# A change to a kernel

A Trainium2 kernel in raw Bass. Each change is traced through the code before it is run; then its result is given, and at the end why.

## The inputs

From the reference program:

~~~python
D_MODEL = 1024
BATCH = 1
SEQ = 256
DEPTH = 1
D_MIX = 2 * D_MODEL
EPS = 1e-6
NEG_INF = -1e30
ATT_WIDTH = D_MIX // 4
ATT_HEAD_DIM = 64
ATT_HEADS = ATT_WIDTH // ATT_HEAD_DIM
MOBA_BLOCK = 256
MOBA_TOPK = 3
MOBA_Q_CHUNK = 32
SSM_WIDTH = D_MIX // 2
SSM_HEAD_DIM = 64
SSM_HEADS = SSM_WIDTH // SSM_HEAD_DIM
SSM_GROUPS = 2
SSM_STATE = 128
SSM_CONV = 4
SSM_CHUNK = 128
SSM_CONV_DIM = SSM_WIDTH + 2 * SSM_GROUPS * SSM_STATE
MLSTM_WIDTH = D_MIX // 4
MLSTM_HEAD_DIM = 128
MLSTM_HEADS = MLSTM_WIDTH // MLSTM_HEAD_DIM
MLSTM_CONV = 4
MLSTM_CHUNK = 128
FFN_HIDDEN = 11 * D_MODEL // 4
FFN_CONV = 3
PROJ_SIZES = (ATT_WIDTH, ATT_WIDTH, ATT_WIDTH,
              SSM_WIDTH, SSM_CONV_DIM, SSM_HEADS,
              2 * MLSTM_WIDTH, MLSTM_WIDTH, MLSTM_WIDTH,
              MLSTM_HEADS, MLSTM_HEADS)
P_IN = sum(PROJ_SIZES)
kernel_name = "hybrid_moba_ssd_mlstm_convglu"
~~~

The reference program's inputs, by name, type and shape:

~~~text
x: float32 [1, 256, 1024]
norm1_w: float32 [1, 1024]
w_in: float32 [1, 1024, 6168]
q_norm_w: float32 [1, 64]
k_norm_w: float32 [1, 64]
ssm_conv_w: float32 [1, 4, 1536]
ssm_conv_b: float32 [1, 1536]
ssm_dt_bias: float32 [1, 16]
ssm_a_log: float32 [1, 16]
ssm_d: float32 [1, 16]
ssm_norm_w: float32 [1, 1024]
mlstm_conv_w: float32 [1, 4, 1024]
mlstm_conv_b: float32 [1, 1024]
mlstm_i_bias: float32 [1, 4]
mlstm_f_bias: float32 [1, 4]
mlstm_norm_w: float32 [1, 512]
w_out: float32 [1, 2048, 1024]
norm2_w: float32 [1, 1024]
ffn_w_up: float32 [1, 1024, 5632]
ffn_conv_w: float32 [1, 3, 2816]
ffn_conv_b: float32 [1, 2816]
ffn_w_down: float32 [1, 2816, 1024]
~~~

## The kernel

This version passes the check below. Parts that the changes do not touch are left out, as marked.

~~~python
from contextlib import ExitStack
import concourse.bass as bass
from concourse import mybir
F32 = mybir.dt.float32
F32R = mybir.dt.float32r
ACT = mybir.ActivationFunctionType
ALU = mybir.AluOpType
AX = mybir.AxisListType
P = 128
EPS = 1e-6
NEG = -1e30
def columns(D, SH):
# ... lines 13 to 25 left out
def build(nc, A, out):
    _, T, D = A["x"].shape
# ... lines 28 to 36 left out
    FC = FH // P
# ... lines 38 to 52 left out
    with ExitStack() as ctx:
# ... lines 54 to 67 left out
        mixT_lo = sb("mixT_lo", [P, 8, T], F32R)
        xn = sb("xn", [P, NT, D])
        yT = xn[:, :, :].rearrange("p a n -> p (a n)").rearrange("p (c t) -> p c t", c=KD)
        stat = sb("stat", [P, 40])
        par = sb("par", [P, P + 4 * FC + 2 + 4 + KD])
        ident = sb("ident", [P, P])
        cmask = sb("cmask", [P, 384])
        ones = sb("ones", [P, P])
        gr = sb("gr", [P, 2, T])
        rbc = sb("rbc", [P, T])
        rdiag = sb("rdiag", [P, NT, P])
        expa = sb("expa", [16, 1])
        ld = sb("ld", [16, T])
        mrow = sb("mrow", [4, T])
        mstart = sb("mstart", [4, 1])
        cols = sb("cols", [P, 6 * 16 + 5 * 4])
        sums = sb("sums", [P, AH, 8])
        sums2 = sb("sums2", [P, 2, NT * AH])
        vaug = sb("vaug", [P, NT, MH, VA])
        mqkT = sb("mqkT", [P, 8, T])
        acc = sb("acc", [P, 2, 2, T])
        junk = acc[:, :, :, :].rearrange("p a b t -> p (a b t)")
        xbcT = sb("xbcT", [P, 12, T])
        qkT = xbcT
        v_att = xbcT[:, 8:12, :].rearrange("p c t -> p (c t)").rearrange("p (c n) -> p c n", c=NT)
        so_b = sb("so_b", [P, 1024])
        so = so_b[:, :].rearrange("p (c n) -> p c n", c=NT)
        seg_b = sb("seg_b", [P, 2048])
        seg = seg_b[:, :].rearrange("p (a h c l) -> p a c h l", a=2, c=NT, h=4)
        w24 = seg_b[:, 2 * P:2 * P + KD * 68].rearrange("p (k n) -> p k n", k=KD)
        xdt_b = sb("xdt_b", [P, 2048])
# ... lines 99 to 108 stand in the diff
        ktok = xw_b[:, 0:512].rearrange("p (h e) -> p h e", h=MH)
        Cst = xw_b[:, 512:512 + MH * VA].rearrange("p (h e) -> p h e", h=MH)
        EL = xw_b[:, 0:1024].rearrange("p (c l) -> p c l", c=KD)
        Wm_b = sb("Wm_b", [P, NT * MH * VA])
        Wm = Wm_b[:, 0:1024].rearrange("p (h c t) -> p h c t", h=MH, c=NT)
        w24hi, w24lo = (m[:, :, :].rearrange("p c t -> p (c t)")[:, 0:KD * 68].rearrange("p (k n) -> p k n", k=KD)
                        for m in (mixT_hi, mixT_lo))
        nu = Wm_b[:, :].rearrange("p (c h e) -> p c h e", c=NT, h=MH)
        st_b = sb("st_b", [P, 1024])
        Sst = st_b[:, :].rearrange("p (g n) -> p g n", g=NG)
        sw = st_b[:, :].rearrange("p (c h t) -> p c h t", c=NT, h=MH)
        low = st_b[:, :].rearrange("p (h j t) -> p h j t", h=2, j=2)
        gv = mqkT[:, 0:4, :].rearrange("p (h j) t -> p h j t", h=2)
        cb_b = sb("cb_b", [P, 512])
        cbT = cb_b[:, :].rearrange("p (g c l) -> p g c l", g=NG, c=NT)
        glu = cb_b[:, :].rearrange("p (i t) -> p i t", i=2)
        pr = [cb_b[:, 0:384], xw_b[:, 0:384], sz_b[:, 1024:1408], sz_b[:, 1536:1920], seg_b[:, 0:384],
              cb_b[:, 0:384], xw_b[:, 0:384], seg_b[:, 384:768]]
        btok = sb("btok", [P, NG, P])
        gT_hi = mixT_hi[:, 0:4, :].rearrange("p (a i) t -> p a i t", a=2)
        gT_lo = mixT_lo[:, 0:4, :].rearrange("p (a i) t -> p a i t", a=2)
        pj = [ctx.enter_context(nc.psum_tensor(f"pj{i}", [P, 1024], F32)) for i in range(2)]
        mx = [ctx.enter_context(nc.psum_tensor(f"mx{i}", [P, 1024], F32)) for i in range(2)]
        bank = [mx[0][:, 0:512], mx[0][:, 512:1024], mx[1][:, 0:512], mx[1][:, 512:1024]]
        def turned_home(c):
            return bank[c][:, 0:T] if c < 4 else pj[1][:, (c - 4) * T:(c - 3) * T]
        four_low, four = (m[:, :].rearrange("p (b x) -> p b x", b=2)[:, :, 0:2 * VA]
                          .rearrange("p b (h e) -> p b h e", e=VA)[:, :, :, 0:P + 1] for m in mx)
        def home2(c):
            return bank[c % 4][:, c // 4 * T:(c // 4 + 1) * T]
        y_home = (bank[2], bank[1], bank[2], bank[3])
        def four_of(ap):
            return ap.rearrange("p (b h) e -> p b h e", b=2)[:, :, :, 0:P + 1]
        C_DT, C_LD, C_DTE = (0, 16), (32, 48), 80
        C_G, C_ENM, C_WI = (96, 100), (104, 108), 112
# ... lines 144 to 148 left out
        names = """x_in0 x_in1 par_in w24_in consts wdma0 wdma1 wdma2 hi_done lo_done lo_pool unit_done
            w0_in0 w0_in1 w0_in2 w0_first w0_hi w0_lo w1_hi w1_lo ssq0_left ssq0_right ssq1_left ssq1_right root_inv diag0 diag1 rt1 xn_first xn_second hT_ps hi_T lo_T w24_hi w24_lo small_ps
            rows_abs rows_e rows_v rows_l expa_r rows_mx rows_kept mb_spread ldb_even ldb_odd rows_ex rows_sc cols_ps cols_ready
# ... lines 152 to 186 left out
        def score_home(h):
            return pj[0][:, h * 512:h * 512 + 384] if h < 2 else bank[h % 2 if h < 4 else h - 4][:, 0:384]
        def turned_p(h):
            return bank[(2, 3, 0, 1)[h % 4]][:, 0:384]
        def out_home(r):
            return bank[3 - r % 2][:, 0:T]
# ... lines 193 to 206 left out
        def ffn_steps(eng, step):
            step(0, 0, first=True)
            with eng.Fori(0, (FJ - 3) // 2) as m:
                step(m * 2 + 1, 1)
                step(m * 2 + 2, 0)
            step(FJ - 2, (FJ - 2) % 2, last=True)
        def lo_ready(eng, u):
# ... lines 214 to 217 left out
            elif isinstance(u, int) and u in POOL_UNITS:
                eng.wait_ge(s.lo_pool, POOL_UNITS.index(u) + 1)
# ... lines 220 to 226 left out
        def _(sp):
# ... lines 228 to 230 left out
            def keep_rows():
                sp.wait_ge(s.rows_mx, 1)
                sp.dma_start(ld_rows.ap().rearrange("o (r t) -> (o r) t", t=T), ld[:, :]).then_inc(s.rows_kept, 16)
                sp.dma_start(m_rows_d.ap().rearrange("o (r t) -> (o r) t", t=T), mrow[:, :]).then_inc(s.rows_kept, 16)
# ... lines 235 to 254 left out
            sp.dma_start(w24, A["w24"].rearrange("p (k n) -> p k n", k=KD)).then_inc(s.w24_in, 16)
            for u in range(1, U_OUT):
                slot_free(u)
                sp.dma_start(wraw[:, u % NR, :], in_unit(u)).then_inc(wdma[u % NR], 16)
                if u == 1:
                    sp.dma_start(par[:, :], A["par"][:, :]).then_inc(s.par_in, 16)
                for job, args in rows_jobs.get(u, []):
                    job(*args)
            for i in range(len(OUT_PAIRS)):
                slot_free(U_OUT + i)
                sp.dma_start(wraw[:, (U_OUT + i) % NR, :], out_unit(i)).then_inc(wdma[(U_OUT + i) % NR], 16)
            def load_up(u, slot, j, half):
                slot_free(u)
                sp.dma_start(wraw[:, slot, :], up_unit(j, half)).then_inc(wdma[slot], 16)
            def load_down(u, slot, j):
                slot_free(u)
                sp.dma_start(wraw[:, slot, :], down_unit(j)).then_inc(wdma[slot], 16)
            for half in range(2):
                load_up(U_FFN + half, (U_FFN + half) % NR, 0, half)
            for half in range(2):
                load_up(step_unit(0, half), step_slot(half), 1, half)
            load_down(step_unit(0, 2), step_slot(2), 0)
            with sp.Fori(0, FJ - 2) as m:
                for half in range(2):
                    load_up(step_unit(m + 1, half), step_slot(half), m + 2, half)
                load_down(step_unit(m + 1, 2), step_slot(2), m + 1)
            load_down(step_unit(FJ - 1, 0), step_slot(0), FJ - 1)
            sp.wait_ge(s.res_ready, 2)
            sp.dma_start(out[0, 0:P, :], x_sb[:, 0, :]).then_inc(s.out_done, 16)
            for k in (2, 3, 4):
                t, at, n = TAIL[k]
# ... lines 286 to 292 stand in the diff
            def const(ins):
                n[0] += 1
                ins.then_inc(s.consts, 1)
                pool.wait_ge(s.consts, n[0])
            const(pool.memset(ones[:, :], 1.0))
            const(pool.memset(x_pad[:, :, D:D + 1], (EPS * D) ** 0.5))
            const(pool.memset(ident[:, :], 0.0))
            const(pool.affine_select(out=ident[:, :], in_=ident[:, :], compare_op=ALU.not_equal, fill=1.0, base=0,
                                     pattern=[[-1, P]], channel_multiplier=1))
            const(pool.memset(vaug[:, :, :, P:VA], 1.0))
            const(pool.memset(cmask[:, :], 0.0))
            const(pool.affine_select(out=cmask[:, 0:P], in_=cmask[:, 0:P], compare_op=ALU.is_ge, fill=NEG, base=0,
                                     pattern=[[-1, P]], channel_multiplier=1))
# ... lines 306 to 311 stand in the diff
            pool.wait_ge(s.w24_hi, 1)
            pool.wait_ge(s.w0_lo, 4)
            nc.gpsimd.tensor_tensor(w24lo, w24, w24hi.bitcast(F32), ALU.subtract).then_inc(s.w24_lo, 1)
            def split(u):
                pool.wait_ge(s.hi_done, hi_count(u))
                nc.gpsimd.tensor_tensor(wlo[:, u % NR, :], wraw[:, u % NR, :], whi[:, u % NR, :].bitcast(F32),
# ... lines 318 to 325 stand in the diff
            pool.wait_ge(s.w_exp, MH * NT)
            wv = Wm_b[:, 0:1024].rearrange("p (a t) -> p a t", t=P)
            pool.affine_select(out=wv, in_=wv, compare_op=ALU.is_ge, fill=0.0, base=0,
                               pattern=[[0, MH * NT], [1, P]], channel_multiplier=-1).then_inc(s.w_sel, 1)
            for u in POOL_UNITS:
                if 10 <= u < 13:
                    split(u)
            for j in range(4):
                pool.wait_ge(s.seg_exp, 4 * NT * (j + 1))
                gv = seg_b[:, (j % 2) * 1024:(j % 2 + 1) * 1024].rearrange("p (a l) -> p a l", l=P)
                pool.affine_select(out=gv, in_=gv, compare_op=ALU.is_ge, fill=0.0, base=0,
                                   pattern=[[0, 8], [1, P]], channel_multiplier=-1).then_inc(s.seg_masked, 1)
            for u in POOL_UNITS:
                if u >= 13:
                    split(u)
        @block.scalar
        def _(act):
            def split(u, slot=None, count=None):
                if slot is None:
                    slot, count = u % NR, landed(u)
                act.wait_ge(wdma[slot], count)
                if not isinstance(u, int) or u >= NR:
                    act.wait_ge(s.unit_done, u - NR + 1)
                nc.scalar.copy(whi[:, slot, :], wraw[:, slot, :]).then_inc(s.hi_done, 1)
            def row_norm(ready, ssq, ms, rt, col, between=None):
                for t in range(NT):
                    if t and between:
                        split(between)
                    act.wait_ge(*ready[t])
                    nc.scalar.activation(junk, x_sb[:, t, :], ACT.Square,
                                         accum_out=stat[:, col + t:col + t + 1]).then_inc(ssq, 1)
                    act.wait_ge(ms, t + 1)
                    r = stat[:, col + 2 + t:col + 3 + t]
                    nc.scalar.activation(r, r, ACT.Sqrt).then_inc(rt, 1)
            def transposed_hi(ps_sem, hi_sem, dst, pcol, banks, only=None):
                for b in range(banks) if only is None else [only]:
                    act.wait_ge(ps_sem, b + 1)
                    for i in range(2):
                        c = 2 * b + i
                        nc.scalar.activation(dst[:, c, :], bank[b][:, i * T:(i + 1) * T], ACT.Copy,
                                             scale=par[:, pcol + c:pcol + c + 1]).then_inc(hi_sem, 1)
# ... lines 367 to 371 left out
            def conv_low(u):
                act.wait_ge(s.unit_done, u + 1)
                if u >= 4:
                    act.wait_ge(s.conv_sum, u - 3)
                nc.scalar.copy(conv_half(u), part_of(conv_home(u), 1)).then_inc(s.conv_low, 1)
            def conv_base(g, b):
                if g:
                    act.wait_ge(s.conv_sum, 2 * g + b - 1)
                    act.wait_ge(s.conv_act, 2 * g + b - 1)
                else:
                    group_computed(g)
                for i in range(2):
                    w, bias = conv_params(g, b, i, 3)
                    nc.scalar.activation(acc[:, b, i, :], conv_block(g, b, i), ACT.Identity,
                                         bias=par[:, bias:bias + 1], scale=par[:, w:w + 1]).then_inc(s.conv_base, 1)
            def conv_act(g, b):
                act.wait_ge(s.conv_done, 2 * g + b + 1)
                c = (g - 3 if g >= 3 else g) * 4 + 2 * b
                nc.scalar.activation((mqkT if g >= 3 else xbcT)[:, c:c + 2, :], acc[:, b, :, :], ACT.Silu).then_inc(s.conv_act, 1)
            def rows_table():
                nc.scalar.preload_act_table_set("natural_log_exp_and_others")
            def silu_table():
                nc.scalar.preload_act_table(ACT.Silu)
            def rows_softplus():
                act.wait_ge(s.par_in, 16)
                act.wait_ge(s.rows_abs, 1)
                nc.scalar.activation(r_e, r_e, ACT.Exp, scale=-1.0).then_inc(s.rows_e, 1)
                nc.scalar.activation(expa[:, :], bias3[0:16, 3:4], ACT.Exp).then_inc(s.expa_r, 1)
                act.wait_ge(s.rows_v, 1)
                nc.scalar.activation(r_l, r_v, ACT.Ln).then_inc(s.rows_l, 1)
# ... lines 402 to 412 stand in the diff
                                             bias=cols[:, C_G[c] + h:C_G[c] + h + 1]).then_inc(s.w_exp, 1)
            def bc_copy():
                act.wait_ge(s.bc_ps, 2)
                nc.scalar.copy(cb_b[:, :], bank[0]).then_inc(s.bc_copied, 1)
                nc.scalar.copy(btok[:, :, :].rearrange("p g n -> p (g n)"), bank[1][:, 0:NG * P]).then_inc(s.bc_copied, 1)
            def st_copy():
                act.wait_ge(s.st_ps, 1)
                nc.scalar.copy(st_b[:, :], mx[1][:, :]).then_inc(s.st_copied, 1)
            def el_exp():
                act.wait_ge(s.el_spread, 32)
                nc.scalar.activation(xw_b[:, 0:1024], xw_b[:, 0:1024], ACT.Exp).then_inc(s.el_ready, 1)
            def seg_exp(j):
                act.wait_ge((s.ldb_even, s.ldb_odd)[j % 2], 16 * (j // 2 + 1))
                for c in range(NT):
                    for h in range(4):
                        nc.scalar.activation(seg[:, j % 2, c, h, :], seg[:, j % 2, c, h, :], ACT.Exp,
                                             bias=cols[:, C_LD[c] + 4 * j + h:C_LD[c] + 4 * j + h + 1]).then_inc(s.seg_exp, 1)
            def mv_copy():
                group_computed(G_MV)
                nc.scalar.copy(vaug[:, :, :, 0:P],
                               pj[G_MV % 2][:, :].rearrange("p (c h d) -> p c h d", c=NT, h=MH)).then_inc(s.mv_ready, 1)
            def cst_copy():
                act.wait_ge(s.cst_ps, 1)
                nc.scalar.copy(four_of(Cst), four_low).then_inc(s.cst_copied, 1)
            def nu0_copy():
                act.wait_ge(s.num0_ps, 1)
                nc.scalar.copy(four_of(nu[:, 0, :, :]), four).then_inc(s.nu_part, 1)
            def qk_square(g):
                group_computed(g)
                nc.scalar.activation(qk_rows[:, g - G_AQ, :], pj[g % 2][:, :], ACT.Square).then_inc(s.qk_sq, 1)
# ... lines 443 to 446 left out
            def qk_evac(i):
                act.wait_ge(s.qkT_ps, i + 1)
                nc.scalar.activation(qkT[:, 4 * i:4 * i + 4, :], mx[0][:, :].rearrange("p (c t) -> p c t", c=4), ACT.Copy,
                                     scale=par[:, p_qn + i:p_qn + i + 1]).then_inc(s.qk_normed, 1)
            def av_copy():
                group_computed(G_AV)
                nc.scalar.copy(v_att, pj[G_AV % 2][:, :].rearrange("p (c n) -> p c n", c=NT)).then_inc(s.av_ready, 1)
# ... lines 454 to 458 left out
            def exp_table():
                nc.scalar.preload_act_table(ACT.Exp)
            def z_low(i):
                act.wait_ge(s.unit_done, U_Z + i + 1)
                nc.scalar.copy(szT[:, 2 * i:2 * i + 2, :], high(i % 2, 1)).then_inc(s.z_low, 1)
# ... lines 464 to 466 left out
            def p_exp(h):
                act.wait_ge(s.p_masked, h + 1)
                for t, (a, b) in enumerate(((0, P), (P, 384))):
                    nc.scalar.activation(pr[h][:, a:b], pr[h][:, a:b], ACT.Exp, scale=SCALE_A,
                                         bias=sums[:, h, 2 + t:3 + t], accum_out=sums[:, h, 4 + t:5 + t]).then_inc(s.p_exp, 1)
            def pT_copy(h):
# ... lines 473 to 475 left out
                nc.scalar.copy(pT[:, h % 4, :], turned_p(h)).then_inc(s.pT_copied, 1)
            def att_hi(r):
                act.wait_ge(s.o_ps, 2 * r + 2)
                nc.scalar.copy(mixT_hi[:, r, :], out_home(r)).then_inc(s.att_hi, 1)
# ... lines 480 to 488 left out
            def y_hi(g):
                for c in range(4 * g, 4 * g + 4):
                    nc.scalar.activation(hT_hi[:, c, :], yT[:, c, :], ACT.Copy, scale=par[:, p_sn + c:p_sn + c + 1]).then_inc(s.ssmT_hi, 1)
# ... lines 492 to 581 left out
            def piece_hi(u, k):
# ... lines 583 to 586 left out
                cs = slice(k * 512, (k + 1) * 512)
                nc.scalar.copy(whi[:, u, cs], wraw[:, u, cs]).then_inc((s.w0_hi, s.w1_hi)[u], 1)
            def h_hi(c):
                act.wait_ge(s.hT_ps, c + 1 if c < 4 else KD)
                nc.scalar.activation(hT_hi[:, c, :], turned_home(c), ACT.Copy, scale=n1[:, c:c + 1]).then_inc(s.hi_T, 1)
            nc.scalar.preload_act_table(ACT.Sqrt)
            act.wait_ge(s.consts, 2)
            def root_of_mean(t, ready, done, other):
# ... lines 595 to 599 left out
                nc.scalar.activation(stat[:, 2 + t:3 + t], stat[:, 4 + t:5 + t], ACT.Sqrt, bias=stat[:, t:t + 1],
                                     scale=1.0 / D).then_inc(s.rt1, 1)
# ... lines 602 to 604 left out
            nc.scalar.activation(rdiag[:, 1, :], ident[:, :], ACT.Copy, scale=stat[:, 3:4]).then_inc(s.diag1, 1)
            nc.scalar.activation(xn[:, 0, D // 2:D], x_sb[:, 0, D // 2:D], ACT.Copy, scale=stat[:, 2:3]).then_inc(s.xn_first, 1)
# ... lines 607 to 615 left out
            nc.scalar.copy(w24hi, w24).then_inc(s.w24_hi, 1)
# ... lines 617 to 626 left out
            def x2_square(half, t):
                act.wait_ge(s.x2_ready, 2 * half + t + 1)
                cs = slice(half * 512, (half + 1) * 512)
                nc.scalar.activation(xn[:, t, cs], x_sb[:, t, cs], ACT.Square,
                                     accum_out=stat[:, 32 + 2 * half + t:33 + 2 * half + t]).then_inc(s.ssq2, 1)
            def x2_hi(half):
                for c in range(4 * half, 4 * half + 4):
# ... lines 634 to 636 left out
                    nc.scalar.activation(hT_hi[:, c, :], home2(c), ACT.Copy, scale=par[:, p_n2 + c:p_n2 + c + 1]).then_inc(s.h2_hi, 1)
# ... lines 638 to 646 left out
            def low_copy(i, h):
                act.wait_ge(s.unit_done, up_count(i, h))
                nc.scalar.copy(low[:, h, :, :], high(h, 1)).then_inc(s.low_copied, 1)
            def gate_base(i, b):
                act.wait_ge(s.gscaled, i + 1)
                for k in range(2):
                    nc.scalar.activation(acc[:, 0, k, :], gr[:, k, :], ACT.Identity,
                                         bias=par[:, bass.ds(i * 2 + (p_fcb + k), 1)],
                                         scale=par[:, bass.ds(i * 2 + (p_fcw + 2 * FC + k), 1)]).then_inc(s.gbase, 1)
            def last_gate(i, b):
                for k in range(2):
# ... lines 658 to 660 left out
                    nc.scalar.activation(acc[:, 0, k, :], gr[:, k, :], ACT.Identity,
                                         bias=par[:, p_fcb + 2 * i + k:p_fcb + 2 * i + k + 1],
                                         scale=par[:, p_fcw + 2 * FC + 2 * i + k:p_fcw + 2 * FC + 2 * i + k + 1]).then_inc(s.gbase, 1)
# ... lines 664 to 668 left out
                    nc.scalar.copy(gT_hi[:, b, k, :], glu[:, k, :]).then_inc(s.ghi, 1)
# ... lines 670 to 674 left out
            def gate_hi(i, b):
                act.wait_ge(s.gprod, i + 1)
                nc.scalar.copy(gT_hi[:, b, :, :], glu).then_inc(s.ghi, 1)
            def step(i, b, first=False, last=False):
# ... lines 679 to 693 left out
            ffn_steps(act, step)
            last_gate(FJ - 1, (FJ - 1) % 2)
        @block.vector
        def _(dve):
# ... lines 698 to 702 left out
                dve.wait_ge(s.vec, n[0])
            def link(ins):
                mark(ins)
                settled()
            def heads(ap, k):
                return ap.unsqueeze(2).to_broadcast([P, ap.shape[1], k])
            def split(u, slot=None):
                if isinstance(u, int) and u in POOL_UNITS:
                    return
                if slot is None:
                    slot = u % NR
                dve.wait_ge(s.hi_done, hi_count(u))
                nc.vector.tensor_tensor(wlo[:, slot, :], wraw[:, slot, :], whi[:, slot, :].bitcast(F32),
                                        ALU.subtract).then_inc(s.lo_done, 1)
            def row_norm(ssq, ms, rt, rows, col, before=None):
                for t in range(NT):
                    if before:
                        before(t)
                    r = stat[:, col + 2 + t:col + 3 + t]
                    dve.wait_ge(ssq, t + 1)
                    nc.vector.tensor_scalar(r, stat[:, col + t:col + t + 1], 1.0 / D, EPS, ALU.mult, ALU.add).then_inc(ms, 1)
                    dve.wait_ge(rt, t + 1)
                    link(nc.vector.reciprocal(r, r))
                    nc.vector.tensor_scalar(xn[:, t, :], x_sb[:, t, :], r, None, ALU.mult).then_inc(rows, 1)
            def transposed_lo(hi_sem, lo_sem, dst_hi, dst_lo, pcol, banks, only=None):
                for b in range(banks) if only is None else [only]:
                    dve.wait_ge(hi_sem, 2 * b + 2)
                    for i in range(2):
                        c = 2 * b + i
                        nc.vector.scalar_tensor_tensor(out=dst_lo[:, c, :], in0=bank[b][:, i * T:(i + 1) * T],
# ... lines 733 to 738 stand in the diff
                mark(nc.vector.tensor_scalar(r_u[0:4, 1, :], r_u[0:4, 1, :], bias3[0:4, 1:2], None, ALU.subtract))
                link(nc.vector.tensor_scalar(r_li, bank[0][64:68, 0:T], bias3[64:68, 2:3], None, ALU.add))
                nc.vector.scalar_tensor_tensor(out=r_e, in0=r_u, scalar=-1.0, in1=r_u, op0=ALU.mult, op1=ALU.max).then_inc(s.rows_abs, 1)
                dve.wait_ge(s.rows_e, 1)
                nc.vector.tensor_scalar(r_v, r_e, 1.0, None, ALU.add).then_inc(s.rows_v, 1)
                dve.wait_ge(s.rows_v, 1)
                link(nc.vector.scalar_tensor_tensor(out=r_e, in0=r_v, scalar=1.0, in1=r_e, op0=ALU.subtract, op1=ALU.subtract))
                dve.wait_ge(s.rows_l, 1)
                link(nc.vector.tensor_tensor(r_l, r_l, r_e, ALU.subtract))
                link(nc.vector.scalar_tensor_tensor(out=r_u, in0=r_u, scalar=0.0, in1=r_l, op0=ALU.max, op1=ALU.add))
            def rows_scans():
                dve.wait_ge(s.expa_r, 1)
                link(nc.vector.tensor_scalar(r_dta, r_u[:, 0, :], expa[:, 0:1], -1.0, ALU.mult, ALU.mult))
                for c in range(NT):
                    q = slice(c * P, (c + 1) * P)
                    mark(nc.vector.tensor_tensor_scan(ld[:, q], ones[0:16, :], r_dta[:, q], 0.0, ALU.mult, ALU.add))
                    mark(nc.vector.tensor_tensor_scan(r_cumf[:, q], ones[0:4, :], r_u[0:4, 1, q], 0.0, ALU.mult, ALU.subtract))
                settled()
                link(nc.vector.tensor_tensor(r_g, r_li, r_cumf, ALU.subtract))
                link(nc.vector.tensor_tensor_scan(mrow[:, 0:P], ones[0:4, :], r_g[:, 0:P], 0.0, ALU.mult, ALU.max))
                link(nc.vector.tensor_tensor(mstart[:, :], r_cumf[:, P - 1:P], mrow[:, P - 1:P], ALU.add))
                link(nc.vector.tensor_tensor_scan(mrow[:, P:T], ones[0:4, :], r_g[:, P:T], mstart[:, 0:1], ALU.mult, ALU.max))
# ... lines 761 to 769 stand in the diff
                nc.vector.tensor_tensor(hi, hi, conv_half(u), ALU.add).then_inc(s.conv_sum, 1)
            def conv_taps(g, b):
                dve.wait_ge(s.conv_base, 4 * g + 2 * b + 2)
                for back in (1, 2, 3):
                    for i in range(2):
                        c = (g - 3 if g >= 3 else g) * 4 + 2 * b + i
                        w = (p_mcw + 8 * (3 - back) if g >= 3 else p_scw + 12 * (3 - back)) + c
                        ins = nc.vector.scalar_tensor_tensor(out=acc[:, b, i, back:T], in0=conv_block(g, b, i)[:, 0:T - back],
                                                             scalar=par[:, w:w + 1], in1=acc[:, b, i, back:T],
                                                             op0=ALU.mult, op1=ALU.add)
                        if back == 3 and i == 1:
                            ins.then_inc(s.conv_done, 1)
                        else:
                            mark(ins)
# ... lines 784 to 790 stand in the diff
                def of(ap):
                    return ap.rearrange("p (h d) -> p h d", h=8)
                if c == 0:
                    nc.vector.tensor_tensor(of(xw_b[:, cs]), ps, heads(cols[:, C_DTE + 8 * half:C_DTE + 8 * half + 8], 64), ALU.mult)
                d = C_DT[c] + 8 * half
                nc.vector.tensor_tensor(of(xdt[:, c, cs]), ps, heads(cols[:, d:d + 8], 64), ALU.mult).then_inc(s.xs_done, 1)
            def skip(g):
                dve.wait_ge(s.conv_act, 2 * g + 2)
                for c in range(4 * g, 4 * g + 4):
                    mark(nc.vector.tensor_scalar(yT[:, c, :], xbcT[:, c, :], par[:, p_D + c:p_D + c + 1], None, ALU.mult))
            def inter_evac():
                dve.wait_ge(s.inter_ps, 1)
                dve.wait_ge(s.el_ready, 1)
                for g in range(NG):
                    el = EL[:, 4 * g:4 * g + 4, :]
                    nc.vector.tensor_tensor(el, bank[2 + g].rearrange("p (c l) -> p c l", c=4), el, ALU.mult).then_inc(s.inter_read, 1)
                dve.wait_ge(s.inter_read, NG)
                settled()
                nc.vector.tensor_tensor(yT[:, :, P:T], yT[:, :, P:T], EL, ALU.add).then_inc(s.inter_done, 1)
            def mt(j):
                dve.wait_ge(s.seg_masked, j + 1)
                dve.wait_ge(s.bc_copied, 2)
                for c in range(NT):
                    cb = cbT[:, j // 2, c, :].unsqueeze(1).to_broadcast([P, 4, P])
                    nc.vector.tensor_tensor(seg[:, j % 2, c, :, :], seg[:, j % 2, c, :, :], cb, ALU.mult).then_inc(s.mt_ready, 1)
            def y_add(j):
                dve.wait_ge(s.y_ps, j + 1)
                if j == 0:
                    dve.wait_ge(s.inter_done, 1)
                yv = yT[:, 2 * j:2 * j + 2, :]
                nc.vector.tensor_tensor(yv, yv, y_home[j].rearrange("p (c t) -> p c t", c=2), ALU.add).then_inc(s.y_added, 1)
            def ktok_evac():
# ... lines 823 to 826 left out
                nc.vector.scalar_tensor_tensor(out=ktok, in0=bank[0].rearrange("p (h e) -> p h e", h=MH), scalar=SCALE_M,
                                               in1=w, op0=ALU.mult, op1=ALU.mult).then_inc(s.ktok_ready, 1)
            def sw_evac(c):
                dve.wait_ge(s.sc_ps, c + 1)
                nc.vector.scalar_tensor_tensor(out=sw[:, c, :, :], in0=bank[3].rearrange("p (h t) -> p h t", h=MH),
                                               scalar=SCALE_M, in1=Wm[:, :, c, :], op0=ALU.mult, op1=ALU.mult).then_inc(s.sw_ready, 1)
            def int1_evac():
                dve.wait_ge(s.int1_ps, 1)
                wi = cols[:, C_WI:C_WI + 4].rearrange("p (b h) -> p b h", b=2).unsqueeze(3).to_broadcast([P, 2, 2, P + 1])
# ... lines 836 to 841 left out
            def m_rows(c):
# ... lines 843 to 846 left out
                link(nc.vector.tensor_tensor(den, den, cols[:, C_ENM[c]:C_ENM[c] + 4], ALU.max))
# ... lines 848 to 886 left out
            def p_scale(h):
                dve.wait_ge(s.p_exp, 2 * h + 2)
                link(nc.vector.reciprocal(sums[:, h, 6:8], sums[:, h, 4:6]))
                for t, (a, b) in enumerate(((0, P), (P, 384))):
# ... lines 891 to 915 left out
            def y_ms():
                dve.wait_ge(s.yg_ssq, 1)
                nc.vector.tensor_scalar(stat[:, 20:24], bank[0][:, 0:4], 1.0 / GC, EPS, ALU.mult, ALU.add).then_inc(s.yg_ms, 1)
# ... lines 919 to 1019 left out
            def piece_lo(u, k):
                cs = slice(k * 512, (k + 1) * 512)
# ... lines 1022 to 1031 left out
            right = slice(D // 2, D)
# ... lines 1033 to 1039 left out
            dve.wait_ge(s.consts, 4)
# ... lines 1041 to 1063 left out
            def add_mix(half, t):
# ... lines 1065 to 1068 left out
                cs = slice(half * 512, (half + 1) * 512)
# ... lines 1070 to 1095 left out
            nc.vector.tensor_copy(rbc[:, :], bank[3][:, 0:T]).then_inc(s.rbc_ready, 1)
# ... lines 1097 to 1127 left out
            def step(i, b, first=False, last=False):
# ... lines 1129 to 1145 left out
            ffn_steps(dve, step)
# ... lines 1147 to 1165 left out
            def add_out(src, k):
                t, at, n = TAIL[k]
                rows = x_sb[:, t, at:at + n]
                return nc.vector.scalar_tensor_tensor(out=rows, in0=src, scalar=stat[:, 38 + t:39 + t], in1=rows, op0=ALU.mult, op1=ALU.add)
# ... lines 1170 to 1178 left out
        def _(pe):
# ... lines 1180 to 1184 left out
            def channels_first(ps, slot, half, turned=None, pieces=None, between=None):
                for k in range(4):
# ... lines 1187 to 1193 left out
                    for c in range(4):
                        w = slice(k * 512 + c * P, k * 512 + (c + 1) * P)
# ... lines 1196 to 1198 left out
            def tokens_first(ps, slot, half):
                for k in range(4):
                    kk = half * 4 + k
                    w = slice(k * 512, (k + 1) * 512)
                    for t in range(NT):
                        q = slice(t * P, (t + 1) * P)
# ... lines 1205 to 1207 left out
            def pairs(home, slot, ks, turned=None):
                for k in ks:
                    if turned:
                        pe.wait_ge(turned, k + 1)
                    for j in range(2):
                        w = slice(k * 256 + j * P, k * 256 + (j + 1) * P)
# ... lines 1214 to 1220 left out
            def rows_times_pair(dst, a_hi, a_lo, slot, first, last, ready=None, z_read=False, ffn=False):
                for k in range(2):
                    if ready:
                        ready(k)
                    for t in range(NT):
                        if z_read and k == 0:
                            pe.wait_ge(s.z_sum, NT + t + 1)
                        q = slice(t * P, (t + 1) * P)
                        for half in range(2):
                            w = slice(k * 1024 + half * 512, k * 1024 + (half + 1) * 512)
# ... lines 1231 to 1233 left out
            def transpose(dst, src, k=P):
                return nc.tensor.transpose(dst, src, ident[0:k, 0:k])
            def mm(dst, a, b, start=True, stop=True):
                return nc.tensor.matmul(dst, a, b, start=start, stop=stop)
            def turn_rows(rows_sem, ps_sem):
                for t in range(NT):
                    pe.wait_ge(rows_sem, t + 1)
                    for c in range(KD):
                        ins = transpose(bank[c // 2][:, (c % 2) * T + t * P:(c % 2) * T + (t + 1) * P], xn[:, t, c * P:(c + 1) * P])
# ... lines 1243 to 1258 left out
            def first_unit(ps):
                for k in range(4):
                    if k == 1:
                        pe.wait_ge(s.xn_first, 1)
                        turn_right(0)
                        pe.wait_ge(s.xn_second, 1)
                        turn_right(1)
                    pe.wait_ge(s.hi_T, k + 1)
                    if k == 0:
                        pe.wait_ge(s.w0_first, 1)
                    else:
                        pe.wait_ge(s.w0_hi, k)
                    for c in range(4):
                        nc.tensor.matmul(ps[:, c * T:(c + 1) * T], whi[:, 0, k * 512 + c * P:k * 512 + (c + 1) * P], hT_hi[:, k, :],
                                         start=k == 0 and c % 2 == 0, stop=False, skip_group_check=True)
                    pe.wait_ge(s.w0_lo, k + 1)
                    for c in range(4):
                        nc.tensor.matmul(ps[:, c * T:(c + 1) * T], wlo[:, 0, k * 512 + c * P:k * 512 + (c + 1) * P], hT_hi[:, k, :],
                                         start=False, stop=False, skip_group_check=True)
                    pe.wait_ge(s.lo_T, k + 1)
                    for c in range(4):
                        ins = nc.tensor.matmul(ps[:, c * T:(c + 1) * T], whi[:, 0, k * 512 + c * P:k * 512 + (c + 1) * P], hT_lo[:, k, :],
                                               start=False, stop=False, skip_group_check=True)
                return ins
            def small_proj():
                pe.wait_ge(s.w24_lo, 1)
                pe.wait_ge(s.lo_T, 5)
                for k in range(KD):
                    pe.wait_ge(s.lo_T, k + 1)
                    ins = products(bank[0][0:68, 0:T], w24hi[:, k, :], w24lo[:, k, :],
                                   hT_hi[:, k, :], hT_lo[:, k, :], k == 0, k == KD - 1)
# ... lines 1290 to 1309 stand in the diff
                    for i in range(4):
                        ins = transpose(bank[half][:, i * P:(i + 1) * P], xbcT[:, 4 * half + i, c * P:(c + 1) * P])
                    ins.then_inc(s.xs_ps, 1)
            def bc():
                pe.wait_ge(s.conv_act, 6)
                pe.wait_ge(s.xs_done, 4)
                for g in range(NG):
                    for c in range(NT):
                        q = slice(c * P, (c + 1) * P)
                        k = 2 * g + c
                        ins = mm(bank[0][:, k * P:(k + 1) * P], xbcT[:, 8 + g, q], xbcT[:, 10 + g, q])
                ins.then_inc(s.bc_ps, 1)
                for g in range(NG):
                    ins = transpose(bank[1][:, g * P:(g + 1) * P], xbcT[:, 8 + g, 0:P])
                ins.then_inc(s.bc_ps, 1)
            def state():
                pe.wait_ge(s.bc_copied, 2)
                pe.wait_ge(s.conv_done, 8)
                mm(bank[2], btok[:, 0, :], xw_b[:, 0:GC])
                mm(bank[3][:, 0:3 * P], btok[:, 1, :], xw_b[:, GC:GC + 3 * P])
                mm(bank[3][:, 3 * P:GC], btok[:, 1, :], xw_b[:, GC + 3 * P:2 * GC]).then_inc(s.st_ps, 1)
            def inter():
                pe.wait_ge(s.st_copied, 1)
                for g in range(NG):
                    for i in range(4):
                        ins = mm(bank[2 + g][:, i * P:(i + 1) * P], Sst[:, g, i * P:(i + 1) * P], xbcT[:, 10 + g, P:T])
                ins.then_inc(s.inter_ps, 1)
            def y_out(j):
                pe.wait_ge(s.mt_ready, NT * (j + 1))
                if j == 0:
                    pe.wait_ge(s.inter_read, NG)
# ... lines 1341 to 1344 left out
                for c in range(NT):
                    for h in range(4):
                        hh = 4 * j + h
                        rows = slice(64 * (h % 2), 64 * (h % 2) + 64)
# ... lines 1349 to 1351 left out
            def kt():
                pe.wait_ge(s.conv_act, 10)
                pe.wait_ge(s.bc_copied, 2)
                for h in range(MH):
                    ins = transpose(bank[0][:, h * P:(h + 1) * P], mqkT[:, 4 + h, 0:P])
                ins.then_inc(s.kt_ps, 1)
            def scores(c):
# ... lines 1359 to 1363 left out
                q = slice(c * P, (c + 1) * P)
                for h in range(MH):
                    ins = mm(bank[3][:, h * P:(h + 1) * P], mqkT[:, 4 + h, q], mqkT[:, h, q])
# ... lines 1367 to 1395 left out
            def s_out(h):
# ... lines 1397 to 1403 left out
                hp = slice(64 * (h % 2), 64 * (h % 2) + 64)
# ... lines 1405 to 1430 left out
            def ml_turn():
                pe.wait_ge(s.ml_rows, NT)
                pe.wait_ge(s.pT_copied, 4)
                for b in range(2):
                    for i in range(2):
                        for c in range(NT):
                            ins = transpose(bank[b][:, i * T + c * P:i * T + (c + 1) * P], nu[:, c, 2 * b + i, 0:P])
                    ins.then_inc(s.mlT_ps, 1)
            def y_ssq():
                pe.wait_ge(s.yg_sum, NG)
                pe.wait_ge(s.mlT_lo, MH)
                for t in range(NT):
                    for g in range(NG):
                        ins = mm(bank[0][:, 2 * t + g:2 * t + g + 1], szT[:, 4 * g, t * P:(t + 1) * P], ones[:, 0:1])
# ... lines 1445 to 1479 left out
            pe.wait_ge(s.consts, 1)
            for _ in range(12):
                mm(bank[3][:, 0:P], ones[:, :], ones[:, :])
            pe.wait_ge(s.consts, 4)
# ... lines 1484 to 1524 left out
            for i, kc in enumerate(OUT_PAIRS[:-1]):
# ... lines 1526 to 1537 left out
            def last_pair(half, t):
                kc, u = OUT_PAIRS[-1], U_FFN - 1
                for k in range(2):
                    a_hi, a_lo = mix(kc + k)
                    w = slice(k * 1024 + half * 512, k * 1024 + (half + 1) * 512)
# ... lines 1543 to 1552 left out
            def spread_r():
                pe.wait_ge(s.rdiag_ready, NT)
                for t in range(NT):
                    ins = mm(bank[3][:, t * P:(t + 1) * P], ones[:, :], rdiag[:, t, :])
# ... lines 1557 to 1581 left out
            def step(i, b, first=False, last=False):
# ... lines 1583 to 1587 left out
            ffn_steps(pe, step)
            lo_ready(pe, step_unit(FJ - 1, 0))
            b, slot = (FJ - 1) % 2, step_slot(0)
            def tail(k, c):
                t, at, n = TAIL[k]
                q, w = slice(t * P, (t + 1) * P), slice(c * 1024 + at, c * 1024 + at + n)
# ... lines 1594 to 1605 left out
def laid_out(inputs):
    import numpy as np
    x = np.ascontiguousarray(inputs["x"])
    D = x.shape[2]
# ... lines 1610 to 1615 left out
    FC = FH // P
# ... lines 1617 to 1624 left out
    col = 0
    for name in ("norm1_w", "norm2_w", "ssm_conv_w", "ssm_conv_b", "mlstm_conv_w", "mlstm_conv_b", "mlstm_norm_w", "ssm_norm_w",
                 "ffn_conv_w", "ffn_conv_b"):
        v = np.asarray(inputs[name]).reshape(-1, P)
        par[:, col:col + v.shape[0]] = v.transpose(1, 0)
        col += v.shape[0]
    for name in ("q_norm_w", "k_norm_w"):
        v = np.asarray(inputs[name])[0]
        par[0:64, col], par[64:128, col] = v, v
        col += 1
    for i, (name, r) in enumerate((("ssm_dt_bias", 0), ("mlstm_f_bias", 0), ("mlstm_i_bias", 64), ("ssm_a_log", 0))):
        v = np.asarray(inputs[name])[0]
        par[r:r + v.shape[0], col + i] = v
    col += 4
    par[:, col:col + KD] = np.repeat(np.asarray(inputs["ssm_d"])[0], D // SH).reshape(KD, P).transpose(1, 0)
    in_pairs = (1, 2, 3, 4, 10, 11)
    w_rows = np.concatenate([rows for g, o in enumerate(groups)
# ... lines 1642 to 1671 left out
~~~

## The check

Each version is built for the chip and then run in the instruction-level simulator with its race detector on. The run must end, and the outputs must be finite and agree with the reference within bounds. A version can fail by a data race, a semaphore race, a deadlock, NaN or inf, wrong values, a read of memory that it has not written, or a refusal by the build. The simulator fills memory that was never written with NaN and refuses most reads of bytes that still belong to an earlier tile.

## Change 1, to the kernel above

~~~diff
--- before.py
+++ after.py
@@ -99,10 +99,11 @@
         xdt = xdt_b[:, :].rearrange("p (c n) -> p c n", c=NT)
         pT = xdt_b[:, 0:4 * 384].rearrange("p (a n) -> p a n", a=4)
         r_u, r_e, r_v, r_l = (xdt_b[0:16, i * 512:(i + 1) * 512].rearrange("r (a t) -> r a t", a=2) for i in range(4))
+        turned_b = xdt_b[:, 0:384]
         sz_b = sb("sz_b", [P, 2048])
         szT = sz_b[:, :].rearrange("p (c t) -> p c t", c=KD)
         qk_rows = sz_b[:, :].rearrange("p (i n) -> p i n", i=2)
-        r_li, r_cumf, r_g, r_enm, r_wi = (sz_b[0:4, i * T:(i + 1) * T] for i in range(5))
+        r_li, r_cumf, r_g, r_enm = (sz_b[0:4, i * T:(i + 1) * T] for i in range(4))
         r_dec = sz_b[0:16, 5 * T:6 * T]
         r_dta = sz_b[0:16, 6 * T:7 * T]
         xw_b = sb("xw_b", [P, 1056])
@@ -286,7 +287,7 @@
                 sp.wait_ge(s.res_ready, k + 1)
                 sp.dma_start(out[0, P:T, at:at + n], x_sb[:, t, at:at + n]).then_inc(s.out_done, 16)
             sp.wait_ge(s.out_done, 16 * 4)
-        NCONST = 9
+        NCONST = 10
         @block.gpsimd
         def _(pool):
             n = [0]
@@ -306,6 +307,7 @@
             const(pool.affine_select(out=cmask[:, P:384], in_=cmask[:, P:384], compare_op=ALU.is_ge, fill=NEG, base=P,
                                      pattern=[[-1, T]], channel_multiplier=1))
             const(pool.memset(mrow[:, :], 0.0))
+            const(pool.memset(turned_b, 0.0))
             assert n[0] == NCONST
             pool.wait_ge(s.w0_in0, 16)
             pool.tensor_copy(whi[:, 0, 0:512], wraw[:, 0, 0:512]).then_inc(s.w0_first, 1)
@@ -318,8 +320,8 @@
                                         ALU.subtract).then_inc(s.lo_pool, 1)
             pool.wait_ge(s.lo_done, 3)
             split(5)
-            pool.wait_ge(s.rows_ex, 3)
-            nc.gpsimd.tensor_tensor(r_dec[:, 0:P], r_dec[:, 0:P], r_u[:, 0, 0:P], ALU.mult).then_inc(s.rows_sc, 1)
+            pool.wait_ge(s.rows_ex, 1)
+            nc.gpsimd.tensor_tensor(turned_b[64:80, 0:P], r_dec[:, 0:P], r_u[:, 0, 0:P], ALU.mult).then_inc(s.rows_sc, 1)
             for u in POOL_UNITS:
                 if 5 < u < 10:
                     split(u)
@@ -402,11 +404,15 @@
             def rows_exps():
                 act.wait_ge(s.rows_mx, 1)
                 nc.scalar.activation(r_dec[:, 0:P], ld[:, 0:P], ACT.Exp, bias=ld[:, P - 1:P], scale=-1.0).then_inc(s.rows_ex, 1)
-                nc.scalar.activation(r_enm, r_enm, ACT.Exp, scale=-1.0).then_inc(s.rows_ex, 1)
-                nc.scalar.activation(r_wi[:, P:T], mrow[:, P:T], ACT.Exp, bias=mstart[:, 0:1], scale=-1.0).then_inc(s.rows_ex, 1)
+                for c, row in enumerate((32, 64)):
+                    nc.scalar.activation(turned_b[row:row + 4, 2 * P:3 * P], r_enm[:, c * P:(c + 1) * P], ACT.Exp,
+                                         scale=-1.0).then_inc(s.rows_ex, 1)
+                nc.scalar.activation(turned_b[64:68, P:T], mrow[:, P:T], ACT.Exp, bias=mstart[:, 0:1], scale=-1.0).then_inc(s.rows_ex, 1)
+                nc.scalar.copy(turned_b[32:48, 0:T], ld[:, :]).then_inc(s.rows_ex, 1)
+                nc.scalar.copy(turned_b[96:100, 0:T], r_g).then_inc(s.rows_ex, 1)
             def w_exp():
                 act.wait_ge(s.mb_spread, 16)
-                act.wait_ge(s.cols_ready, 3)
+                act.wait_ge(s.cols_ready, 6)
                 for h in range(MH):
                     for c in range(NT):
                         nc.scalar.activation(Wm[:, h, c, :], Wm[:, h, c, :], ACT.Exp, scale=-1.0,
@@ -733,6 +739,7 @@
                                                        scalar=par[:, pcol + c:pcol + c + 1], in1=dst_hi[:, c, :].bitcast(F32),
                                                        op0=ALU.mult, op1=ALU.subtract).then_inc(lo_sem, 1)
             def rows_softplus():
+                dve.wait_ge(s.consts, 10)
                 dve.wait_ge(s.small_ps, 1)
                 mark(nc.vector.tensor_scalar(r_u[:, 0, :], bank[0][0:16, 0:T], bias3[0:16, 0:1], None, ALU.add))
                 link(nc.vector.tensor_scalar(r_u[:, 1, :], bank[0][32:48, 0:T], -1.0, None, ALU.mult))
@@ -761,9 +768,16 @@
                 nc.vector.tensor_tensor(r_enm, r_cumf, mrow[:, :], ALU.add).then_inc(s.rows_mx, 1)
             def cols_copy():
                 dve.wait_ge(s.cols_ps, 1)
-                nc.vector.tensor_scalar(cols[:, C_LD[0]:C_LD[1] + 16], bank[0][:, C_LD[0]:C_LD[1] + 16], -1.0, None, ALU.mult).then_inc(s.cols_ready, 1)
-                nc.vector.tensor_copy(cols[:, 0:C_LD[0]], bank[0][:, 0:C_LD[0]]).then_inc(s.cols_ready, 1)
-                nc.vector.tensor_copy(cols[:, C_DTE:116], bank[0][:, C_DTE:116]).then_inc(s.cols_ready, 1)
+                def two(at, n, step=P):
+                    return bank[0][:, at:at + 2 * step].rearrange("p (c x) -> p c x", c=2)[:, :, 0:n]
+                def both(at, n):
+                    return cols[:, at:at + 2 * n].rearrange("p (c x) -> p c x", c=2)
+                nc.vector.tensor_scalar(both(C_LD[0], 16), two(32, 16), -1.0, None, ALU.mult).then_inc(s.cols_ready, 1)
+                nc.vector.tensor_copy(both(C_DT[0], 16), two(0, 16)).then_inc(s.cols_ready, 1)
+                nc.vector.tensor_copy(cols[:, C_DTE:C_DTE + 16], bank[0][:, 64:80]).then_inc(s.cols_ready, 1)
+                nc.vector.tensor_copy(both(C_G[0], 4), two(96, 4)).then_inc(s.cols_ready, 1)
+                nc.vector.tensor_copy(both(C_ENM[0], 4), two(2 * P + 32, 4, 32)).then_inc(s.cols_ready, 1)
+                nc.vector.tensor_copy(cols[:, C_WI:C_WI + 4], bank[0][:, P + 64:P + 68]).then_inc(s.cols_ready, 1)
             def conv_sum(u):
                 dve.wait_ge(s.conv_low, u - 1)
                 hi = part_of(conv_home(u), 0)
@@ -784,7 +798,7 @@
                     if back < 3:
                         settled()
             def xs_evac(c, half):
-                dve.wait_ge(s.cols_ready, 3)
+                dve.wait_ge(s.cols_ready, 6)
                 dve.wait_ge(s.xs_ps, 2 * c + half + 1)
                 ps = bank[half].rearrange("p (h d) -> p h d", h=8)
                 cs = slice(half * GC, (half + 1) * GC)
@@ -1290,20 +1304,15 @@
                 ins.then_inc(s.small_ps, 1)
             def cols_turn():
                 pe.wait_ge(s.rows_sc, 1)
-                pe.wait_ge(s.rows_ex, 3)
+                pe.wait_ge(s.rows_ex, 6)
                 pe.wait_ge(s.conv_done, 5)
-                lo, hi = slice(0, P), slice(P, T)
-                for col, src in ((C_DT[0], r_u[:, 0, lo]), (C_DT[1], r_u[:, 0, hi]), (C_LD[0], ld[:, lo]), (C_LD[1], ld[:, hi]),
-                                 (C_DTE, r_dec[:, lo])):
-                    transpose(bank[0][:, col:col + 16], src, 16)
-                for col, src in ((C_G[0], r_g[:, lo]), (C_G[1], r_g[:, hi]), (C_ENM[0], r_enm[:, lo]), (C_ENM[1], r_enm[:, hi]),
-                                 (C_WI, r_wi[:, hi])):
-                    ins = transpose(bank[0][:, col:col + 4], src, 4)
+                for i in range(3):
+                    ins = transpose(bank[0][:, i * P:(i + 1) * P], turned_b[:, i * P:(i + 1) * P])
                 ins.then_inc(s.cols_ps, 1)
             def xs_turn(c):
                 if c == 0:
                     pe.wait_ge(s.conv_act, 4)
-                    pe.wait_ge(s.cols_ready, 3)
+                    pe.wait_ge(s.cols_ready, 6)
                 else:
                     pe.wait_ge(s.xs_done, 2)
                 for half in range(2):
~~~

### Trace

1. The hunks, in order.
- `turned_b = xdt_b[:, 0:384]` is a new [128, 384] fp32 view, and `r_wi` is dropped.
- `NCONST` goes from 9 to 10.
- Pool adds `memset(turned_b, 0.0)`, the tenth `consts` increment.
- Pool waits `rows_ex >= 1` instead of 3 and writes `turned_b[64:80, 0:P]` instead of `r_dec`.
- ACT `rows_exps` now increments `rows_ex` six times, five of them on writes into `turned_b`.
- `w_exp`, `xs_evac` and `xs_turn` wait `cols_ready >= 6`.
- DVE `rows_softplus` waits `consts >= 10`.
- DVE `cols_copy` makes six reads of `bank[0]` and six `cols_ready` increments.
- PE `cols_turn` waits `rows_ex >= 6` and makes three 128×128 transposes into `bank[0][:, 0:384]`.

2. Aliases of `turned_b`. `r_u` is `xdt_b[0:16, 0:512]`, so `r_u[:, 0, :]` is `turned_b[0:16, 0:256]` and `r_u[:, 1, 0:128]` is `turned_b[0:16, 256:384]`. `r_e`, `r_v` and `r_l` start at column 512 and lie outside. All new ACT and Pool writes start at partition 32, 64 or 96, so none lands on `r_u`. Only the memset overlaps it.

3. Can the memset race the `r_u` writes, and is every byte of `turned_b` written before the transposes? `dve.wait_ge(s.consts, 10)` stands before the first `tensor_scalar(r_u...)`. `const()` waits after each increment, so the value 10 means the memset finished. The printed calls are ones, x_pad, ident twice, vaug, cmask three times, mrow and turned_b, which makes ten and matches the assert. ACT writes follow `rows_mx`, which DVE raises after the scans that read `r_u`. The Pool write follows Pool's own wait on `consts`. Gaps such as partitions 16:32 hold zeros, so the transposes read no unwritten bytes.

4. The writes to `turned_b`, by block.
- Columns 0:128 hold dt at partitions 0:16, ld at 32:48, dec·dt at 64:80 (Pool) and g at 96:100.
- Columns 128:256 hold dt at 0:16, ld at 32:48, wi at 64:68 (`turned_b[64:68, P:T]`) and g at 96:100.
- Columns 256:384 hold enm chunk 0 at 32:36 and enm chunk 1 at 64:68.

The Pool write (64:80, columns 0:128) and the ACT write (64:68, columns 128:256) share partitions but not columns. The regions are disjoint.

5. The mapping in `cols_copy`. After transpose i, `bank[0]` column i·128+p holds partition p.
- `two(32,16)` gives 32:48 and 160:176, ld of both chunks, going to `cols` 32:64, and `C_LD = (32, 48)`.
- `two(0,16)` gives 0:16 and 128:144, going to 0:32.
- Columns 64:80 go to 80:96.
- `two(96,4)` spans 96:352 and gives 96:100 and 224:228, going to 96:104.
- `two(288,4,32)` gives 288:292 and 320:324, which are partitions 32:36 and 64:68 of block 2, going to 104:112.
- Columns 192:196 are partitions 64:68 of block 1, going to 112:116.

The widest view ends at 352, inside the 384 written columns, and every value reaches its old column.

6. `rows_ex` and the Pool wait of 1. Which increment can meet it? The first comes from the activation writing `r_dec[:, 0:P]`. The Trainium skill, PSUM page, states that the ScalarE queue is strict FIFO and that an increment attached to an instruction fires on its completion. The passing code also uses partial counts on ACT streams, for example `p_exp >= 2*h+2`, but this case rests on the FIFO statement: the value 1 belongs to the `r_dec` writer. Pool's other input, `r_u[:, 0, 0:P]`, is finished before `rows_mx`, which ACT awaited before that activation. PE waits for the full 6 plus `rows_sc >= 1`, which covers every writer.

7. The ACT reads. `ld`, `r_g`, `r_enm`, `mrow` and `mstart` are all produced by DVE before or at the `rows_mx` increment, with `link`/`settled` between them. `r_enm` is no longer changed in place, and in the printed code its only reader was the removed transpose. `r_dec` is no longer overwritten by Pool, and its only printed reader was also a removed transpose. `keep_rows` only reads `ld` and `mrow`, so read meets read there.

8. Legality of the shifted partitions. ACT reads 0:16 or 0:4 and writes at 32, 64 or 96, all quadrant starts with at most 16 partitions. Bias pointers stay on the input's partitions. Pool reads `r_dec` and `r_u` on 0:16 and writes 64:80. The Trainium skill, GPSIMD Engine Reference, says core k owns partitions 16k to 16k+15 for ordinary compute, while its extended table gives core 0 reach to 0-15 and 64-79 and core 4 the same pair. That table is stated not to govern `tensor_tensor`, so it does not prove the shift legal. Whether the build accepts a Pool output on other partitions than its inputs, the Trainium skill does not say. Both inputs start at partition 0, so the rule on unequal input starts is met. The question stays open as a possible refusal, with no printed line forcing it.

9. `cols_ready`. The total rises from 3 to 6, and the three printed waits follow. DVE readers such as `m_rows` and `int1_evac` come after the wait in `xs_evac`, if the omitted schedule puts them there. `seg_exp` reads `cols[:, C_LD...]` on ACT with no wait of its own and depends on an earlier `w_exp`, whose wait is now the full count. The schedule and part of `ktok_evac` are left out.

10. PSUM `bank[0]`. The transposes now cover columns 0:384 rather than 0:116, still one bank. The earlier content, `small_ps` in columns 0:256, was read by DVE before `rows_mx`, which precedes `rows_ex >= 6`. The waits on `conv_done >= 5` are kept. `xs_turn(0)` overwrites the bank only after `cols_ready >= 6`, when all six DVE reads are complete. Only DVE reads the bank in that window.

11. Reuse of `xdt_b`. `xs_evac` writes `xdt[:, c, cs]` over `turned_b` after `cols_ready >= 6`, which follows `cols_ps`, the increment on the last transpose. Matmuls complete in program order, so all three reads are done. Pool's read of `r_u` is covered through `rows_sc`. `pT` is used later still.

12. Deadlock. The memset precedes Pool's first outside wait, so `consts` reaches 10 unconditionally. Pool's wait is loosened, and ACT's six increments need only `rows_mx`. No cycle is added.

13. Weighing. No printed line gives a certain fault. The riskiest new access is the memset over `r_u`, closed by `dve.wait_ge(s.consts, 10)`. The open risks are a refusal of the shifted Pool output and a stale `cols_ready` count in omitted lines, both only possible. The forecast is a pass.

Verdict before the run: it passes the check (chance of passing: 77 in 100).

### Result

The version failed with a data race.

~~~text
RaceCondition: Serialization hazard (Pool instruction with Q7 core 4 writing SBUF partitions 64-79 then Pool instruction with Q7 core 0 writing SBUF partitions 64-79): the earlier instruction is Pool instruction #18 and engine Pool is only synchronized with Pool instructions through #17 when the current instruction issues; two Q7 cores both reading, or both writing, the same 16 SBUF partitions at the same time can corrupt data and hang the Pool engine (seen on trn2 hardware). Make the Pool engine wait for the earlier instruction's completion before it issues the current one.
Earlier instruction:
I-232 :  PL TensorTensor wait:S[hi_done]>=4 out=[dt.float32r@wlo_set+4096:[[6144, 128], [1, 2048]]] in=[dt.float32@w_b_set+4104:[[6152, 128], [1, 2048]], dt.float32@whi_set+4096:[[6144, 128], [1, 2048]]] op=AluOpType.subtract  update:S[lo_pool]++1
Current instruction:
I-234 :  PL TensorTensor wait:S[rows_ex]>=1 out=[dt.float32@xdt_b_set+131072:[[2048, 16], [1, 128]]] in=[dt.float32@sz_b_set+1280:[[2048, 16], [1, 128]], dt.float32@xdt_b_set:[[2048, 16], [1, 128]]] op=AluOpType.mult  update:S[rows_sc]++1
~~~

## Trying a fix

The message pairs Pool instruction #18, the unit-5 `split` whose `wlo` output spans 128 partitions, with the new product. In the split, core 4 writes partitions 64-79. The product's output `turned_b[64:80, 0:P]` starts at partition 64, and cores are counted from that start, so core 0 writes them. Pool is synchronized only through #17: `rows_ex >= 1` orders ACT, not the split. The changed output line set this off; the old `r_dec` output gave partitions 0-15 to core 0 in both. The mirror slip follows: a later 128-partition split can start core 4 on 64-79 while core 0 still writes the product. A repair that keeps the shifted output on Pool needs a completion wait or an explicit drain on each side. Waits beside the product cover every neighbouring split and keep the single-block layout.

~~~diff
--- before.py
+++ after.py
@@ -322,5 +322,7 @@
             split(5)
             pool.wait_ge(s.rows_ex, 1)
+            pool.wait_ge(s.lo_pool, POOL_UNITS.index(5) + 1)
             nc.gpsimd.tensor_tensor(turned_b[64:80, 0:P], r_dec[:, 0:P], r_u[:, 0, 0:P], ALU.mult).then_inc(s.rows_sc, 1)
+            pool.wait_ge(s.rows_sc, 1)
             for u in POOL_UNITS:
                 if 5 < u < 10:
~~~

The `lo_pool` wait uses the same index formula as `lo_ready` and finishes the unit-5 split before the product. The `rows_sc` wait finishes the product before the next split. Both increments come from instructions already issued, so neither wait adds a cycle. The count rests on the left-out `POOL_UNITS`, likely in issue order. The remaining risk is a second fault in the six column copies or in left-out readers of `cols`; none is visible in the printed lines. Chance of passing: 88 in 100.

The patched version passed the check.

The pass confirms that the two completion waits together remove the reported overlap; the patched version was not run on a chip. Neither wait was tested alone. The message names only the pair of `split(5)` and the product, which the `lo_pool` wait orders; the `rows_sc` wait guards the mirror pair, which no run reported and which needs a unit between 5 and 10 in the left-out `POOL_UNITS`. The patch cures the fault and keeps the shifted output. It gives up the overlap of the product with the splits on either side. The index in `POOL_UNITS.index(5) + 1` rests on a left-out list, as the forecast says.

## Why change 1 failed

The deciding rule comes from the message: two Q7 cores must not both write, or both read, the same 16 partitions at once. The Trainium skill, GPSIMD Engine Reference, states that consecutive Pool instructions are no barrier between cores. Before the change every core kept its own partitions from one instruction to the next, so no two cores both wrote, or both read, the same 16. The message says corruption and hangs were seen on trn2.

The trace in hindsight. Step 8 reached the instruction but asked only about legality: "The question stays open as a possible refusal, with no printed line forcing it." It never looked at the Pool neighbours. It applied core k on partitions 16k to 16k+15 as a fixed map, which is false for an output that starts at partition 64. Step 6 checked the inputs of the Pool product and the ACT count, not the Pool queue.

The printed code shows `split(5)` directly ahead with no wait on `lo_pool`, and a loop of further splits directly behind. The GPSIMD page cited in step 8 carries the warning about consecutive Pool instructions.

Step 4's "The regions are disjoint" is true of bytes only. Step 13's "No printed line gives a certain fault" is false, and it wrongly ranked the memset as the riskiest access. Step 7 says of `r_dec` that "its only printed reader was also a removed transpose"; the Pool product reads `r_dec` too, as step 6 knew, and the `rows_ex` wait covers that read. The refusal it feared did not occur, since the patched version keeps the shifted output. The counts in steps 3, 5 and 9 hold.

To carry over. For each operand of a GpSimd compute instruction, count the cores from the operand's start partition. Compare them with the cores of every other Pool instruction that may still be running beside it, even on other tensors.
